# A change to a kernel

A Trainium2 kernel in raw Bass. Each change is traced through the code before it is run; then its result is given, and at the end why.

## The inputs

From the reference program:

~~~python
D_MODEL = 2048
BATCH = 1
SEQ = 256
DEPTH = 1
CHUNK = 64
D_MIX = D_MODEL
NORM_EPS = 1e-6
DSA_WIDTH = D_MIX // 2
DSA_HEAD_DIM = 128
DSA_HEADS = DSA_WIDTH // DSA_HEAD_DIM
IDX_HEADS = 16
IDX_DIM = 64
TOPK_MAX = 256
ROPE_THETA = 10000.0
RWKV_WIDTH = D_MIX - DSA_WIDTH
RWKV_HEAD_DIM = 64
RWKV_HEADS = RWKV_WIDTH // RWKV_HEAD_DIM
DECAY_LORA = 64
AICL_LORA = 64
GATE_LORA = 160
GN_EPS = 64e-5
N_GROUPS = 4
EXPERTS_PER_GROUP = 4
N_EXPERTS = N_GROUPS * EXPERTS_PER_GROUP
TOP_K_IN_GROUP = 2
D_EXPERT = 512
DSA_SPLITS = (DSA_WIDTH, DSA_WIDTH, DSA_WIDTH, IDX_HEADS * IDX_DIM, IDX_DIM, IDX_HEADS)
RWKV_SPLITS = (RWKV_WIDTH, DECAY_LORA, RWKV_WIDTH, RWKV_WIDTH, AICL_LORA, GATE_LORA)
DSA_COLS = sum(DSA_SPLITS)
RWKV_COLS = sum(RWKV_SPLITS)
IN_COLS = DSA_COLS + RWKV_COLS
A_HEADS = 8
A_EXPAND = 128
A_HEAD_V = 128
A_WIDTH = A_HEADS * A_EXPAND
A_CHUNK = 16
B_GROUPS = ((128, 1), (512, 4), (2048, 16))
B_HEADS_PER_GROUP = 4
B_HEAD_DIM = 64
C_WIDTH = 768
def setup_inputs(seed=0):
    out = dict(first_inputs(seed))
    for name, value in second_inputs(seed + 1).items():
        if name != "x":
            out[name + "_2"] = value
    return out
def setup_inputs(seed=0):
    import zlib
    import numpy as np
    out = dict(_drawn_inputs(seed))
    spreads = {}
    factors = {'q_gain': 7.277,
     'k_gain': 8.0,
     'k_k': 22.336,
     'k_a': 3.0,
     'ln_x_w': 6.824,
     'ln_x_b': 26.91,
     'b_route_group': 8.0,
     'b_route_expert': 29.315,
     'rel_bias_2': 49.662,
     'mix_norm_pre_2': 5.194,
     'mix_norm_post_2': 86.251,
     'b_gate_2': 37.926,
     'hgrn_norm_w_2': 53.989,
     'conv_b_2': 64.0,
     'conv_ln_g_2': 200.0,
     'conv_ln_b_2': 200.0,
     'mlp_norm_pre_2': 21.656,
     'mlp_norm_post_2': 88.651,
     'g_ffn': 4.797}
    for name, (base, spread) in spreads.items():
        noise = np.random.default_rng([zlib.crc32(name.encode()), seed]).standard_normal(out[name].shape)
        drawn = base * np.exp(spread * noise) if base else spread * noise
        out[name] = __import__('jax').numpy.asarray(drawn.astype(out[name].dtype))
    for name, factor in factors.items():
        out[name] = (out[name] * factor).astype(out[name].dtype)
    return out
~~~

## The kernel

This version passes the check below. Parts that the changes do not touch are left out, as marked.

~~~python
from contextlib import ExitStack
import numpy as np
import concourse.bass as bass
from concourse import mybir
F32 = mybir.dt.float32
F32R = mybir.dt.float32r
U32 = mybir.dt.uint32
ALU = mybir.AluOpType
ACT = mybir.ActivationFunctionType
AX = mybir.AxisListType
P = 128
D = 2048
S = 256
T = S // P
KT = D // P
RING = 8
FEW = 4
KC = 4
NB = 512
# ... lines 20 to 29 left out
W1 = IN1 // 24
NG, EPG = 4, 4
NE = NG * EPG
FE = 512
# ... lines 34 to 76 left out
    half = width // 2
# ... lines 78 to 109 left out
class Steps:
    def __init__(self, engine, sem):
        self.engine, self.sem, self.n = engine, sem, 0
    def __call__(self, ins):
        self.n += 1
        ins.then_inc(self.sem, 1)
        self.engine.wait_ge(self.sem, self.n)
        return ins
class Ring:
# ... lines 119 to 123 left out
    def packed(self, cols, slots):
        flat = self.buf[:].rearrange("p s k n -> p (s k n)")
        return flat[:, 0:slots * KC * cols].rearrange("p (s k n) -> p s k n", s=slots, n=cols)
    def load(self, sp, slot, src, k, cols=NB, view=None):
# ... lines 128 to 130 left out
    def first(self, sp, src, slots=RING, begin=0, view=None):
# ... lines 132 to 135 left out
    def rest(self, sp, src, iters, body, slots=RING):
        per, base = body // slots, [n - 1 for n in self.loads]
# ... lines 138 to 149 left out
    def used(self, iters, body, slots=RING):
        for n in range(slots):
            self.uses[n] += iters * body // slots
class Split:
# ... lines 154 to 165 left out
    def begin_scalar(self, sc, cols=lambda j: NB):
# ... lines 167 to 171 left out
    def begin_vector(self, ve, cols=lambda j: NB):
# ... lines 173 to 179 left out
    def begin_tensor(self, pe):
        pe.sem_inc(self.half_used, 2)
# ... lines 182 to 189 left out
    def chunks(self, make, engine, i, first, last, cols=lambda j: NB):
# ... lines 191 to 200 left out
    def hi_half(self, sc, j, half, i, cols=NB):
# ... lines 202 to 210 left out
    def hi(self, sc, j, i, cols=NB):
        for half in range(2):
            self.hi_half(sc, j, half, i, cols)
    def lo_half(self, ve, j, half, i, cols=NB):
# ... lines 215 to 218 left out
    def lo(self, ve, j, i, cols=NB):
        for half in range(2):
            self.lo_half(ve, j, half, i, cols)
    def use_half(self, pe, j, half, out, parts, k0, first, last, cols=NB, tiles=T, i=0):
# ... lines 223 to 233 left out
    def use(self, pe, j, i, out, parts, k0, first, last, cols=NB, tiles=T):
        if not self.ready:
            pe.wait_ge(self.act_lo, k0 // KC + 1)
        for half in range(2):
# ... lines 238 to 244 left out
def inverse_root(nc, step, x, y, tmp, asked, rooted):
    step.engine.sem_inc(asked, 1)
# ... lines 247 to 255 left out
class Chip:
    def __init__(self, nc, ctx, dram):
        self.nc, self.dram = nc, dram
        self.psum = ctx.enter_context(nc.psum_tensor("psum", [P, 8, 512], F32))
        self.const = ctx.enter_context(nc.sbuf_tensor("const", [P, MAIN], F32))
        self.ring = Ring(nc, lambda n: ctx.enter_context(nc.semaphore(n)),
                         ctx.enter_context(nc.sbuf_tensor("ring", [P, RING, KC, NB], F32)))
        self.cols = ctx.enter_context(nc.sbuf_tensor("cols", [P, P], F32))
        self.warm = ctx.enter_context(nc.sbuf_tensor("warm", [P, 1], F32))
    def c(self, name):
        at, n = COL[name]
        return self.const[:, at:at + n]
    def warm_root(self):
        self.nc.scalar.activation(self.warm[:], self.c("ones")[:, 0:1], ACT.Sqrt)
class Stage:
    def __init__(self, chip, name):
        self.chip, self.name, self.ctx, self.sems = chip, name, ExitStack(), []
# ... lines 273 to 280 left out
    def sb(self, name, shape, dt=F32):
        return self.ctx.enter_context(self.chip.nc.sbuf_tensor(f"{self.name}_{name}", shape, dt))
    def sem(self, name):
        self.sems.append(self.chip.nc.alloc_semaphore(f"{self.name}_{name}"))
        return self.sems[-1]
    def steps(self, engine, name):
        return Steps(engine, self.sem(name))
CC = {}
# ... lines 289 to 291 left out
    CC[_k] = (_n, _r)
    _n += _r
NPAR = _n
def load_parameters(chip, x, y, sums, zero, first_weights):
    nc, ring, d = chip.nc, chip.ring, chip.dram
    with Stage(chip, "par") as st:
        rows = st.sb("rows", [P, P])
        loaded, rows_in, turned, cleared = (st.sem(n) for n in ("loaded", "rows_in", "turned", "cleared"))
        x_in = [st.sem(f"x_in{t}") for t in range(T)]
        with nc.Block() as block:
# ... lines 302 to 308 left out
            def _(pe):
                for slot in range(RING):
                    pe.sem_inc(ring.free[slot], 1)
                pe.wait_ge(loaded, 16)
                pe.wait_ge(rows_in, 16 * len(CC))
# ... lines 314 to 321 left out
            def _(sc):
                sc.dma_start(chip.const[:], d["consts"][:, 0:MAIN]).then_inc(loaded, 16)
# ... lines 324 to 328 left out
                sc.wait_ge(loaded, 16)
# ... lines 330 to 333 left out
class Normed:
    def __init__(self, chip, st, x, y, sums, out, gain, shift=None):
        self.chip, self.x, self.y, self.sums, self.out, self.gain, self.shift = chip, x, y, sums, out, gain, shift
# ... lines 337 to 340 left out
    def bank(self, g):
        return self.chip.psum[:, 2 + g % 6]
# ... lines 343 to 349 left out
    def scale(self, q):
        at = slice(q * NB, (q + 1) * NB)
        for t in range(T):
            ins = self.chip.nc.vector.tensor_scalar(self.y[:, t, at], self.x[:, t, at], self.rs[:, t:t + 1], None, ALU.mult)
            ins.then_inc(self.scaled, 1)
# ... lines 355 to 362 left out
    def leave_scalar(self, sc, q):
        g = 2 * q
        sc.wait_ge(self.turned, g + 1)
        for k in (2 * g, 2 * g + 1):
            ins = self.chip.nc.scalar.activation(self.out[:, k], self.bank(g)[:, k % 2 * S:(k % 2 + 1) * S], ACT.Identity,
                                                 scale=self.gain[:, k:k + 1],
                                                 bias=0.0 if self.shift is None else self.shift[:, k:k + 1])
        ins.then_inc(self.left, 1)
    def leave_vector(self, ve, q):
        g = 2 * q + 1
        ve.wait_ge(self.turned, g + 1)
        for k in (2 * g, 2 * g + 1):
            ins = self.chip.nc.vector.tensor_scalar(self.out[:, k], self.bank(g)[:, k % 2 * S:(k % 2 + 1) * S],
                                                    self.gain[:, k:k + 1],
                                                    0.0 if self.shift is None else self.shift[:, k:k + 1], ALU.mult, ALU.add)
        ins.then_inc(self.left2, 1)
# ... lines 379 to 395 left out
class Modulation:
    def __init__(self, chip, ctx):
        nc = chip.nc
        self.chip, self.used, self.loaded, self.left, self.start = chip, 0, 0, 0, 0
        self.row = ctx.enter_context(nc.sbuf_tensor("ada_row", [P, NB], F32))
        self.copied, self.stored = (ctx.enter_context(nc.semaphore(f"ada_{n}")) for n in ("copied", "stored"))
        at = CC["c_2"][0]
        self.c = lambda k: chip.cols[:, at + k:at + k + 1].broadcast_to([P, 32])
        self.bank = lambda part: chip.psum[:, 7]
    def source_next(self, i, j):
        return self.source(i, self.SPARE + j)
    def source(self, i, j):
# ... lines 408 to 446 stand in the diff
        self.loaded += RING
    def end(self, upto):
        ring, n = self.chip.ring, (upto - self.start) // RING
        ring.loads, ring.uses = [x + n - 1 for x in self.loads], [x + n for x in self.uses]
    def load(self, sp, upto):
        for j in range(self.loaded, upto):
            self.chip.ring.load(sp, j % RING, self.source(0, 0), self.loads[j % RING] + (j - self.start) // RING)
            self.loaded += 1
    def use(self, pe, n):
        ring, nc = self.chip.ring, self.chip.nc
        for j in range(self.used, self.used + n):
            part, k = divmod(j, KT)
            if k == 0 and part:
                pe.wait_ge(self.copied, part)
            pe.wait_ge(ring.full[j % RING], 16 * (self.uses[j % RING] + (j - self.start) // RING + 1))
            for b in range(4):
                mm = nc.tensor.matmul(self.bank(part)[32 * b:32 * b + 32], self.c(k), ring.buf[:, j % RING, b],
                                      start=(k == 0), stop=(k == KT - 1))
            mm.then_inc(ring.free[j % RING], 1)
        self.used += n
    def leave(self, sc):
        last = self.left * KT + KT - 1
        sc.wait_ge(self.chip.ring.free[last % RING], self.uses[last % RING] + (last - self.start) // RING + 2)
        self.row_out(sc)
    def row_out(self, sc):
        part, nc = self.left, self.chip.nc
        if part:
            sc.wait_ge(self.stored, 16 * part)
        nc.scalar.copy(self.row[:], self.bank(part)).then_inc(self.copied, 1)
        sc.wait_ge(self.copied, part + 1)
        to = self.chip.dram["mod"][0, part * D:(part + 1) * D].rearrange("(b n) -> b n", n=NB)
# ... lines 478 to 481 left out
def rwkv(chip, mixT, ada, next_weights):
    nc, d, bank = chip.nc, chip.dram, chip.psum
# ... lines 484 to 491 left out
    half = lambda i: slice(H * i, H * i + H)
    heads = lambda a: a.rearrange("p t (h c) -> p t h c", h=RH)
    with Stage(chip, "rw") as st:
# ... lines 495 to 502 left out
        part = lambda i, n=1: pool_[:, 2048 * i:2048 * (i + n)]
# ... lines 504 to 518 left out
        flat = lambda a: a.rearrange("p t n -> p (t n)")
# ... lines 520 to 538 left out
        at = lambda r0, a, n: d["proj1"][r0:r0 + S, DSA_COLS + a:DSA_COLS + a + n].rearrange("(t p) n -> p t n", p=P)
        mu_of = lambda a, n: row(d["rwkv_shift_mix"][:, a:a + n])
        with nc.Block() as block:
# ... lines 542 to 579 left out
            def _(ve):
# ... lines 581 to 588 left out
                ve.sem_inc(mixed, 1)
# ... lines 590 to 596 left out
                ve.sem_inc(asked, 1)
# ... lines 598 to 614 left out
                ve.sem_inc(exps, 1)
# ... lines 616 to 678 left out
            def _(sc):
# ... lines 680 to 701 left out
                for dst, sign in ((fall, -1.0), (grow[:], 1.0)):
                    for t in range(T):
                        ins = nc.scalar.activation(two(dst)[:, t], c4[:, t], ACT.Exp, scale=sign)
                    ins.then_inc(act, 1)
# ... lines 706 to 731 left out
            def _(pe):
# ... lines 733 to 794 left out
                pe.wait_ge(ada.copied, 4)
# ... lines 796 to 932 left out
        with nc.Block() as block:
# ... lines 934 to 941 left out
            def _(ve):
# ... lines 943 to 957 left out
                ve.sem_inc(ready, 1)
# ... lines 959 to 975 left out
    ring, bank = chip.ring, chip.psum
# ... lines 977 to 1032 left out
def normed_parts(chip, name, x, y, parts, gain, ada, inputs):
    nc, bank = chip.nc, chip.psum
    with Stage(chip, name) as st:
        mean, scale, tmp = st.sb("mean", [P, T]), st.sb("scale", [P, T]), st.sb("tmp", [P, T])
        summed, dve, asked, rooted, scaled, turned, hi_made, lo_made = (
            st.sem(n) for n in ("summed", "dve", "asked", "rooted", "scaled", "turned", "hi_made", "lo_made"))
        groups = KT // 2
        src = lambda k: bank[:, k // 2 % 4, k % 2 * S:(k % 2 + 1) * S]
        with nc.Block() as block:
# ... lines 1042 to 1046 left out
            def _(sc):
                for t in range(T):
                    nc.scalar.activation(y[:, t], x[:, t], ACT.Square, accum_out=mean[:, t:t + 1]).then_inc(summed, 1)
                root(nc, mean[:], scale[:], asked, rooted)
                for g in range(groups):
                    sc.wait_ge(turned, g + 1)
                    for k in (2 * g, 2 * g + 1):
                        ins = nc.scalar.activation(parts[0][:, k], src(k), ACT.Identity, scale=gain[:, k:k + 1])
                    ins.then_inc(hi_made, 1)
            @block.vector
            def _(ve):
                step = Steps(ve, dve)
                ve.wait_ge(summed, T)
# ... lines 1060 to 1063 left out
                for g in range(groups):
                    ve.wait_ge(hi_made, g + 1)
                    for k in (2 * g, 2 * g + 1):
                        ins = nc.vector.scalar_tensor_tensor(parts[1][:, k], src(k), gain[:, k:k + 1],
                                                             parts[0][:, k].bitcast(F32), ALU.mult, ALU.subtract)
                    ins.then_inc(lo_made, 1)
# ... lines 1070 to 1081 left out
class Routing:
    def __init__(self, ctx, nc):
        sb = lambda n, s, dt=F32: ctx.enter_context(nc.sbuf_tensor(f"rt_{n}", s, dt))
# ... lines 1085 to 1102 left out
def route(chip, y, rt, back, gain, ada, inputs, source):
    nc, d, bank = chip.nc, chip.dram, chip.psum
    N = NG + NE
    with Stage(chip, "route") as st:
# ... lines 1107 to 1115 left out
        size, rank, of = st.sb("size", [P, NG]), st.sb("rank", [P, NG]), st.sb("of", [P, NG, NG])
# ... lines 1117 to 1119 left out
        (w_hi, w_lo, made, copied, turned, dve, gone, exps, picked, counted, slotted, weighed,
         backs, gathered, hi_made, lo_made) = (
            st.sem(n) for n in ("w_hi", "w_lo", "made", "copied", "turned", "dve", "shifted",
# ... lines 1123 to 1129 left out
        with nc.Block() as block:
# ... lines 1131 to 1135 left out
            def _(pe):
# ... lines 1137 to 1142 left out
                pe.wait_ge(copied, 1)
# ... lines 1144 to 1151 left out
                    nc.tensor.matmul(bank[:, 2, 0:NG], chip.c("ones"), pick[:, t], start=(t == 0), stop=(t == T - 1))
                nc.tensor.matmul(bank[:, 2, NG:2 * NG], mask("rt_ahead"), pick[:, 0], start=True, stop=True)
                nc.tensor.matmul(bank[:, 2, 2 * NG:3 * NG], chip.c("ones"), pick[:, 0], start=True, stop=False)
# ... lines 1155 to 1157 left out
                pe.wait_ge(ada.copied, 6)
# ... lines 1159 to 1277 left out
def experts(chip, x1, rt, back, he, sums, ada, mod, modc, squares, source, next_weights):
    nc, ring, bank, d = chip.nc, chip.ring, chip.psum, chip.dram
# ... lines 1280 to 1282 left out
    base = lambda s: n_up + s * one
    rank = lambda s: ROUNDS[s][0]
    tiles = lambda s: T if rank(s) == 0 else 1
# ... lines 1286 to 1288 left out
    with Stage(chip, "moe") as st:
# ... lines 1290 to 1295 left out
        act_done, he_done, turned, heT_hi, heT_lo, added, placed, returned = (
# ... lines 1297 to 1303 left out
        flat = lambda k: bank[:, 4 + k].rearrange("p (k s) -> p k s", k=2)
        one_tile = bank[:, 4].rearrange("p (k s) -> p k s", k=KC)
        with nc.Block() as block:
# ... lines 1307 to 1315 left out
            def _(pe):
# ... lines 1317 to 1322 left out
                def down(s, j0, ended=None):
                    pe.wait_ge(heT_lo, s + 1)
                    for b in range(4):
# ... lines 1326 to 1329 left out
                        split.use(pe, j0 + b, 0, lambda t, b=b: bank[0:rows(s), low(s, b) + t], he_parts(s), 0, True, True,
                                  tiles=tiles(s))
# ... lines 1332 to 1472 left out
    nc, ring, bank, d = chip.nc, chip.ring, chip.psum, chip.dram
    flat = act[:].rearrange("p (t k) s -> p t (k s)", t=T)
# ... lines 1475 to 1481 left out
    base = lambda e: n_up + e * one
    at = lambda i, e, step, first: i * (per * step) + (e * step + first)
# ... lines 1484 to 1493 left out
        act_done, he_done, turned, heT_hi, heT_lo, added = (
            st.sem(n) for n in ("act_done", "he_done", "turned", "heT_hi", "heT_lo", "added"))
        weight, squares, warm = st.sb("weight", [P, D]), st.sb("squares", [P, T, D // NB]), st.sb("warm", [P, 1])
        ss, rs, nt = (st.sb(n, [P, T]) for n in ("ss", "rs", "nt"))
        rows_in, dve, squared, asked, rooted, summed, stored = (
            st.sem(n) for n in ("rows_in", "dve", "squared", "asked", "rooted", "summed", "stored"))
# ... lines 1500 to 1673 left out
        mm = nc.tensor.transpose(bank[:, q * P:(q + 1) * P], x, ident)
# ... lines 1675 to 1677 left out
class Ticks:
    def __init__(self, *parts):
        self.now, self.parts = 0, [[part, next(part)] for part in parts]
    def __call__(self):
        for item in self.parts:
            while item[1] is not None and item[1] <= self.now:
                item[1] = next(item[0], None)
        self.now += 1
    def rest(self):
        while any(due is not None for _, due in self.parts):
            self()
# ... lines 1689 to 1701 left out
        self.chip = chip
# ... lines 1703 to 1726 left out
    def vector(self, ve):
        nc, step = self.chip.nc, Steps(ve, self.dve)
        yield 0
        step(nc.vector.memset(self.tab[BUCKETS:BUCKETS + 1], NEG))
        yield 2
        ve.wait_ge(self.tab_in, 32)
        step(nc.vector.tensor_copy(self.tabw, over(self.tab[:], 2, P)))
        ve.sem_inc(self.wide, 1)
        for h in range(BH):
            yield 4 + h
            ve.wait_ge(self.made, h + 1)
            nc.vector.tensor_copy(self.vec[:, h], self.chip.psum[:, 4 + h % 4, 0:BVEC]).then_inc(self.vecs, 1)
# ... lines 1739 to 1742 left out
        self.chip, self.start, self.stored = chip, start, stored
        self.acc = yT[:, GH + 2:GH + 2 + CT]
# ... lines 1745 to 1764 left out
        for x, at in ((self.a, self.C0), (self.g, self.C0 + CW)):
            sp.dma_start(x, d["proj2"][:, at:at + CW].rearrange("(t p) n -> p t n", p=P)).then_inc(self.ag_in, 16)
    def tensor(self, pe, bias):
        chip, nc, bank = self.chip, self.chip.nc, self.chip.psum
# ... lines 1769 to 1784 left out
                mm = nc.tensor.matmul(bank[:, 7, n * S:n * S + S], chip.c("ones"), (self.acc, self.sq)[n][:, c],
                                      start=(c == 0), stop=(c == CT - 1))
            mm.then_inc(self.summed, 1)
    def scalar(self, sc):
        nc, bank = self.chip.nc, self.chip.psum
# ... lines 1790 to 1803 left out
    def vector(self, ve):
        nc, bank, acc, step = self.chip.nc, self.chip.psum, self.acc, Steps(ve, self.dve)
        yield self.start - 6
        step(nc.vector.memset(self.uT[:, :, 0:self.PAD], 0.0))
        ve.wait_ge(self.turned, 1)
        step(nc.vector.tensor_copy(self.tapT.rearrange("p c k -> p (c k)"), bank[:, 7, 0:CT * CK]))
        yield self.start + 4
        ve.wait_ge(self.sig, 1)
        nc.vector.tensor_tensor(self.a, self.a, self.g, ALU.mult).then_inc(self.glu, 1)
        n, done = step.n, CT // 2
        for j in range(CK):
            for half in range(2):
                yield self.start + self.TAPS + 2 * j + half
                if j == 0:
                    ve.wait_ge(self.left, done)
                else:
                    ve.wait_ge(self.dve, n - 1)
                for c in range(half * done, half * done + done):
                    x, w = self.uT[:, c, j:j + S], self.tapT[:, c, j:j + 1]
                    if j == 0:
                        ins = nc.vector.tensor_scalar(acc[:, c], x, w, self.col("conv_b_2")[:, c:c + 1], ALU.mult, ALU.add)
                    else:
                        ins = nc.vector.scalar_tensor_tensor(acc[:, c], x, w, acc[:, c], ALU.mult, ALU.add)
                ins.then_inc(self.dve, 1)
                n += 1
        yield self.end
        step.n = n
        ve.wait_ge(self.dve, n)
        ve.sem_inc(self.centred, 1)
        yield self.end + 2
        ve.wait_ge(self.summed, 1)
        step(nc.vector.tensor_scalar(self.mean, bank[:, 7, 0:S], 1.0 / CW, None, ALU.mult))
        step(nc.vector.tensor_tensor(acc[:], acc[:], over(self.mean, 1, CT), ALU.subtract))
        yield self.end + 3
        step(nc.vector.tensor_tensor(self.sq, acc[:], acc[:], ALU.mult))
        ve.sem_inc(self.centred, 1)
        yield self.end + 6
        ve.wait_ge(self.summed, 2)
        step(nc.vector.tensor_scalar(self.var, bank[:, 7, S:2 * S], 1.0 / CW, 1e-6, ALU.mult, ALU.add))
        inverse_root(nc, step, self.var, self.rs, self.nt, self.asked, self.rooted)
        yield self.end + 7
        step(nc.vector.tensor_tensor(acc[:], acc[:], over(self.rs, 1, CT), ALU.mult))
        ve.sem_inc(self.ready, 1)
# ... lines 1847 to 1850 left out
        self.chip, self.yT, self.start, self.stored = chip, yT, start, stored
# ... lines 1852 to 1859 left out
        self.at, self.at01 = tiled(rooms.flat(2 * W, GH * T * P), P), tiled(rooms.slot(0, 0, GH * P), P)
# ... lines 1861 to 1872 left out
        self.turns = [([x[:, t, g * P:(g + 1) * P] for g in (2 * i, 2 * i + 1) for t in range(T)], dst[:, 2 * i:2 * i + 2])
                      for x, dst in ((self.af, self.z), (self.aq, self.qT)) for i in range(GH // 2)]
        self.after = start + self.FIRST + self.EACH * self.LEVELS
# ... lines 1876 to 1885 left out
        part = lambda j: d["proj2"][:, j * GW:(j + 1) * GW].rearrange("(t p) n -> p t n", p=P)
# ... lines 1887 to 1898 left out
        nc, bank = self.chip.nc, self.chip.psum
        for g, (src, _) in enumerate(self.turns):
# ... lines 1901 to 1941 left out
        nc, bank, step = self.chip.nc, self.chip.psum, Steps(sc, self.act)
# ... lines 1943 to 1993 left out
        nc, bank, step = self.chip.nc, self.chip.psum, Steps(ve, self.dve)
        at_, n = CC["hgrn_lb_logits_2"]
        logits = self.chip.cols[:, at_:at_ + n]
        e, lb, la, l1, kT, pre, suf, qh, kh, at = (self.e, self.lb, self.la, self.l1, self.kT, self.pre, self.suf, self.qh,
                                                   self.kh, self.at)
# ... lines 1999 to 2085 left out
class DilatedAttention:
    EACH = 5
    def __init__(self, chip, st, rooms, yT, start, stored):
        self.chip, self.yT, self.start, self.stored = chip, yT, start, stored
# ... lines 2090 to 2102 left out
        self.turns = [([x[:, t, i * P:(i + 1) * P] for i in (2 * g, 2 * g + 1) for t in range(T)], dst[:, 2 * g:2 * g + 2])
                      for x, dst in ((self.q, self.qT), (self.k, self.kT)) for g in range(BW // P // 2)]
# ... lines 2105 to 2109 left out
        part = lambda j: d["proj2"][:, 4 * GW + j * BW:4 * GW + (j + 1) * BW].rearrange("(t p) n -> p t n", p=P)
# ... lines 2111 to 2121 left out
        chip, nc, bank, n3 = self.chip, self.chip.nc, self.chip.psum, len(GROUPS)
# ... lines 2123 to 2125 left out
        for g, (src, _) in enumerate(self.turns):
# ... lines 2127 to 2170 left out
    def scalar(self, sc):
        nc, bank, n3 = self.chip.nc, self.chip.psum, len(GROUPS)
# ... lines 2173 to 2176 left out
        for m, (t, s) in enumerate(self.items):
# ... lines 2178 to 2188 left out
            for b in range((n3 * (t + 1) + 3) // 4):
                w = min(4, n3 * (t + 1) - 4 * b)
                ins = nc.scalar.copy(self.probT[:, 4 * b:4 * b + w].rearrange("p i n -> p (i n)"), bank[:, 6 + b, 0:w * P])
            ins.then_inc(self.pt_left, 1)
# ... lines 2193 to 2196 left out
    def vector(self, ve):
        nc, bank, n3, step = self.chip.nc, self.chip.psum, len(GROUPS), Steps(ve, self.dve)
        for m, (t, s) in enumerate(self.items):
            keys = (t + 1) * P
            yield self.item(m)
            if m == 0:
                ve.wait_ge(self.bias_in, 32)
            ve.wait_ge(self.lg, m + 1)
            if m >= 2:
                ve.wait_ge(self.expd, m - 1)
            b, x = self.bias[t].rearrange("p (g s) n -> p g s n", g=n3)[:, :, s], self.logit[:, m % 2, :, 0:keys]
            step(nc.vector.scalar_tensor_tensor(x[:, 0:2], bank[:, 4].rearrange("p (g n) -> p g n", g=2)[:, :, 0:keys],
                                                BD ** -0.5, b[:, 0:2], ALU.mult, ALU.add))
            step(nc.vector.scalar_tensor_tensor(x[:, 2], bank[:, 5, 0:keys], BD ** -0.5, b[:, 2], ALU.mult, ALU.add))
            nc.vector.tensor_reduce(self.most[:, m % 2], x, AX.XY, ALU.max, negate=True).then_inc(self.masked, 1)
            yield self.item(m) + 2
            ve.wait_ge(self.expd, m + 1)
            step(nc.vector.reciprocal(self.total[:, m % 2], self.total[:, m % 2]))
            p = self.prob[:, m % 2, :, 0:keys]
            nc.vector.tensor_scalar(p, p, self.total[:, m % 2], None, ALU.mult).then_inc(self.normd, 1)
# ... lines 2217 to 2222 left out
class Merge:
    def __init__(self, chip, st, rooms, yT, part, post):
        self.chip, self.yT, self.post = chip, yT, post
        self.at = slice(part * D, (part + 1) * D)
# ... lines 2227 to 2233 left out
        (self.used, self.taken, self.dve, self.turned, self.m_hi, self.m_lo, self.row_in, self.rows_in, self.row_made,
         self.squared, self.left) = (
            st.sem(f"mg_{n}") for n in ("used", "taken", "dve", "turned", "m_hi", "m_lo", "row_in", "rows_in", "row_made",
# ... lines 2237 to 2239 left out
    def gates(self, sp, i):
        for b in range(3):
            sp.dma_start(self.gate[i % 2][b], gate_rows(self.chip.dram, b * ROUNDS2 + i)).then_inc(self.gates_in[i % 2], 16)
def second_mixers(chip, x1, yT, gain, shift, sums, squares, weights, next_weights):
    nc, ring, d, bank = chip.nc, chip.ring, chip.dram, chip.psum
    n_in = len(BLOCKS)
    body = (WO0 + ROUNDS2) * KC
    cols = lambda j: W2 if j < n_in * KC else NB
# ... lines 2248 to 2250 left out
    with Stage(chip, "mx") as st:
# ... lines 2252 to 2257 left out
        rooms.work = early.enter_context(nc.sbuf_tensor("mx_work", [P, n_work], F32))
# ... lines 2259 to 2266 left out
        da = DilatedAttention(chip, st, rooms, yT, hg.after + 16, in_dram)
# ... lines 2268 to 2270 left out
        with nc.Block() as block:
            @block.sync
            def _(sp):
                tick = Ticks(rows_.sync(sp), conv.sync(sp), hg.sync(sp, rows_), da.sync(sp, hg))
                for j in range(body):
# ... lines 2276 to 2282 left out
                    if c == 0 and i == 0:
                        sp.wait_ge(da.ov_left, items)
# ... lines 2285 to 2309 left out
            def _(pe):
                tick = Ticks(rows_.tensor(pe), conv.tensor(pe, rows_), hg.tensor(pe, conv), da.tensor(pe, hg))
# ... lines 2312 to 2325 left out
                def product(j, i, q, half):
# ... lines 2327 to 2329 left out
                    if i == 0:
# ... lines 2331 to 2333 left out
                        if first and b == 2:
                            pe.wait_ge(da.ov_left, items)
                    elif first:
                        pe.wait_ge(mg.used, 3 * (i - 1) + b + 1)
                    split.use_half(pe, j, half, lambda t: bank[:, of_span(b).start + t], split.parts, RANGES[q] * KC,
                                   first, last)
                def last_product(j, b, c, half):
                    if b == half == 0:
                        pe.wait_ge(mg.m_lo, c + 1)
                    if c == half == 0:
                        pe.wait_ge(mg.used, 3 * ROUNDS2 - 2 + min(b, 2))
# ... lines 2345 to 2374 left out
            def _(sc):
                tick = Ticks(conv.scalar(sc), hg.scalar(sc), da.scalar(sc))
# ... lines 2377 to 2397 left out
                nc.scalar.copy(ones2[:], chip.c("ones")[0:33, :]).then_inc(b_hi, 1)
# ... lines 2399 to 2402 left out
                for j in range(body):
                    n, c = divmod(j, KC)
                    g = n - n_in + 1
                    for half in range(2):
# ... lines 2407 to 2417 left out
                        for q, r in enumerate(RANGES):
                            if half == 1 and j == ABC0 * KC - 3 + q + q // 2:
                                split.done(sc, (ABC0 - 1) * KC + r)
                                sc.wait_ge(*((hg.left2, GH // 2) if r < 2 else (conv.finished, CT)))
                                if r == 2:
                                    sc.wait_ge(da.ov_left, items)
# ... lines 2424 to 2440 left out
            def _(ve):
                tick = Ticks(rows_.vector(ve), conv.vector(ve), hg.vector(ve), da.vector(ve))
                step = Steps(ve, mg.dve)
                def product(i, b):
                    x = mg.gate[i % 2][b]
                    nc.vector.tensor_tensor(x, x, bank[:, of_span(b)], ALU.mult).then_inc(mg.used, 1)
# ... lines 2447 to 2457 left out
                for j in range(body):
                    n, c = divmod(j, KC)
                    g, i = n - n_in + 1, n - ABC0
                    for half in range(2):
# ... lines 2462 to 2477 left out
                        if 0 < i <= ROUNDS2 and c == 0:
# ... lines 2479 to 2482 left out
                            else:
                                x = mg.gate[(i - 1) % 2]
                                ve.wait_ge(mg.used, 3 * i)
# ... lines 2486 to 2488 left out
                        if 0 < i <= ROUNDS2 and c == 2 and half == 0:
                            ve.wait_ge(mg.m_hi, 2 * i)
                            for h in range(2):
                                ks = slice(4 * (i - 1) + 2 * h, 4 * (i - 1) + 2 * h + 2)
                                ins = nc.vector.tensor_tensor(mg.parts[1][:, ks], mg.wide(bank[:, 6 + h]),
                                                              mg.parts[0][:, ks].bitcast(F32), ALU.subtract)
                            ins.then_inc(mg.m_lo, 1)
# ... lines 2496 to 2506 left out
class SparseAttention:
    A, B, C, E = 46, 68, 104, 156
    def __init__(self, chip, st, pool, lent, qkT, mixT, in_dram):
        self.chip, self.mixT, self.in_dram = chip, mixT, in_dram
# ... lines 2511 to 2515 left out
        at = 3 * T * AW
# ... lines 2517 to 2649 left out
    def scalar(self, sc):
# ... lines 2651 to 2663 left out
        for t in range(T):
            for h2 in range(IH // 2):
                yield self.score_tick(t, h2) + 1
                sc.wait_ge(self.scored, n + 1)
                if n >= 2:
                    sc.wait_ge(self.added, n - 1)
# ... lines 2670 to 2735 left out
    def vector(self, ve):
# ... lines 2737 to 2740 left out
        tick = self.A
# ... lines 2742 to 2754 left out
        ve.sem_inc(self.ready, 1)
        step(nc.vector.memset(self.work, NEG))
        def score(t, h2):
            n = t * (IH // 2) + h2
            ve.wait_ge(self.relued, n + 1)
            for j in range(2):
# ... lines 2761 to 2765 left out
                else:
                    nc.vector.scalar_tensor_tensor(a, x, w[:, t, h:h + 1], a, ALU.mult, ALU.add).then_inc(self.added, 1)
                    ve.wait_ge(self.added, n + 1)
# ... lines 2769 to 2793 left out
        tick = self.C + 12
# ... lines 2795 to 2799 left out
        for a in range(2):
            for t in range(T):
# ... lines 2802 to 2808 left out
                for _ in self.rotate(step, by_head(self.rot[:, a, t], NH), x, self.cs[:, :, t], NH, HD // 2,
                                     by_head(tmp[:, 0, 0:AW // 2], NH)):
                    tick += 1
                    yield tick
            ve.sem_inc(self.ready, 1)
# ... lines 2814 to 2833 left out
def first_stream(chip, pool, sums, qkT, actT, gain, weights, dst, first_row, ada, next_weights):
    nc, ring, d, bank = chip.nc, chip.ring, chip.dram, chip.psum
    blocks = len(BLOCKS1)
    body = blocks * KC
    rows = dst[first_row:first_row + S].rearrange("(t p) (b n) -> b p t n", p=P, n=W1)
    pair = lambda n: slice(n % 2 * T, n % 2 * T + T)
    tiles = lambda a: a.rearrange("p (t n) -> p t n", t=T)
    flat = ring.buf[:].rearrange("p s k n -> p (s k n)")
    with Stage(chip, "in1") as st:
        split = Split(st, ring, actT, body, slots=FEW, width=W1, view=ring.packed(W1, FEW))
        norm = Normed(chip, st, tiles(pool[:, 0:T * D]), tiles(pool[:, T * D:]), sums, actT, gain)
        out = st.sb("out", [P, 2, T, W1])
        evicted, zeroed, conditioned = (st.sem(n) for n in ("evicted", "zeroed", "conditioned"))
        stored = [st.sem(f"stored{n}") for n in range(2)]
        def in_dram(engine, n):
            for q in range(2):
# ... lines 2850 to 2856 stand in the diff
                tick = Ticks(da.sync(sp), ada.spare_sync(sp))
                sp.dma_start(d["proj1"][0:1, DSA_COLS:IN1], qkT[0:1, 0:RW_COLS]).then_inc(zeroed, 16)
                ring.first(sp, weights, FEW, 3, split.view)
                for j in range(body):
                    tick()
                    m = j + FEW
                    if m < body:
                        ring.load(sp, m % FEW, weights(0, m), ring.loads[m % FEW] + m // FEW, W1, split.view)
                    tick()
                tick.rest()
# ... lines 2867 to 2873 stand in the diff
                in_dram(sp, blocks)
            @block.tensor
            def _(pe):
                tick = Ticks(da.tensor(pe), ada.spare_tensor(pe))
                split.begin_tensor(pe)
                norm.tensor(pe)
                for j in range(body):
                    n, c = divmod(j, KC)
                    for half in range(2):
                        if c == half == 0 and n >= 2:
                            pe.wait_ge(evicted, n - 1)
                        if n == 0 and half == 0:
                            pe.wait_ge(split.act_lo, c + 1)
                        split.use_half(pe, j, half, lambda t: bank[:, pair(n).start + t, 0:W1], split.parts, c * KC,
                                       c == half == 0, c == KC - 1 and half == 1, W1)
                        tick()
                tick.rest()
            @block.scalar
            def _(sc):
                tick = Ticks(da.scalar(sc), ada.spare_scalar(sc))
# ... lines 2894 to 2897 left out
                for j in range(2):
                    split.hi(sc, j, 0, W1)
                norm.parts_hi(sc, split)
                at, n = CC["c_2"]
                nc.scalar.activation(chip.cols[:, at:at + n], chip.cols[:, at:at + n], ACT.Silu).then_inc(conditioned, 1)
                for j in range(body):
                    n, c = divmod(j, KC)
                    for half in range(2):
                        if j + 2 < body:
                            split.hi_half(sc, j + 2, half, 0, W1)
                        if c == half == 0 and n > 0:
                            store(n - 1)
                        if c == KC - 1 and half == 1:
                            split.done(sc, j)
                            if n >= 2:
                                sc.wait_ge(stored[n % 2], 16 * (n // 2))
                            nc.scalar.copy(out[:, n % 2], bank[:, pair(n), 0:W1]).then_inc(evicted, 1)
                        tick()
                tick.rest()
# ... lines 2917 to 2923 stand in the diff
                norm.parts_lo(ve, split, lambda: split.lo(ve, 0, 0, W1), lambda: split.lo(ve, 1, 0, W1))
                for j in range(body):
                    for half in range(2):
                        if j + 2 < body:
                            split.lo_half(ve, j + 2, half, 0, W1)
# ... lines 2929 to 2935 stand in the diff
    up = d["w_e_up"][0].rearrange("e (c k p) n -> e c p k n", p=P, k=KC)
    down = d["w_e_down"][0].rearrange("e (k p) (b n) -> e b p k n", p=P, n=NB)
    def staggered(i, j, n_up, per):
        one = n_up + KC
        m, q = i * per + (j - n_up) // one, (j - n_up) % one
        if isinstance(i, int) and m < 0:
            return True, 0, j
        if isinstance(i, int) and m == SLICES - 1:
            return False, m, q
        return (True, m + 1, q) if q < n_up else (False, m, q - n_up)
    def expert(kind, e, q):
        return (gate, up, down)[kind][bass.ds(e, 1), q].rearrange("b p k n -> (b p) k n")
    win2, w_gate = weight_blocks(d["w_in_2"][0], W2), weight_blocks(d["w_gate_2"][0], NB)
# ... lines 2949 to 2951 left out
    def stream(i, j):
        n, c = divmod(j, KC)
# ... lines 2954 to 2968 left out
def program(nc, d):
    src = load_order(d)
    with ExitStack() as ctx:
        chip = Chip(nc, ctx, d)
        gain = lambda n: chip.cols[:, CC[n][0]:CC[n][0] + KT]
        actT = ctx.enter_context(nc.sbuf_tensor("actT", [P, KT, S], F32))
        ada = Modulation(chip, ctx)
        with Stage(chip, "pro") as st:
            pool, qkT, sums0 = st.sb("pool", [P, 2 * T * D]), st.sb("qkT", [P, 2 * NH * S]), st.sb("sums", [P, T, 1])
            tiles = lambda n: pool[:, n * T * D:(n + 1) * T * D].rearrange("p (t n) -> p t n", t=T)
# ... lines 2979 to 2982 left out
        x1 = ctx.enter_context(nc.sbuf_tensor("x1", [P, T, D], F32))
# ... lines 2984 to 2987 left out
        with ExitStack() as moe:
            rt = Routing(moe, nc)
            y = actT[:].rearrange("p (t k) s -> p t (k s)", t=T)
            with Stage(chip, "rin") as rin:
                inputs = RouteInputs(chip, rin)
                normed_parts(chip, "norm_ffn", x1, y, rt.parts, gain("g_ffn"), ada, inputs)
                he, sums = y[:, 0, 0:T * FE].rearrange("p (t n) -> p t n", t=T), y[:, 1]
# ... lines 2995 to 3037 left out
~~~

## The check

Each version is built for the chip and then run in the instruction-level simulator with its race detector on. The run must end, and the outputs must be finite and agree with the reference within bounds. A version can fail by a data race, a semaphore race, a deadlock, NaN or inf, wrong values, a read of memory that it has not written, or a refusal by the build. The simulator fills memory that was never written with NaN and refuses most reads of bytes that still belong to an earlier tile.

## Change 1, to the kernel above

~~~diff
--- before.py
+++ after.py
@@ -408,39 +408,108 @@
         part, k = divmod(self.loaded + j, KT)
         w = self.chip.dram["w_ada_2"][0]
         return w[k * P:(k + 1) * P, part * D:(part + 1) * D].rearrange("p (b n) -> p b n", n=NB)
-    SPARE = 48
-    def spares(self, st, tiles, conditioned):
-        self.tiles, self.conditioned = tiles, conditioned
+    SPARE, BY_VECTOR = 48, (0, 2)
+    def spares(self, st, tiles):
+        self.tiles = tiles
         self.filled, self.spent = [st.sem(f"filled{n}") for n in range(2)], st.sem("spent")
+        self.base = self.used
     def spare_tick(self, j):
         return 9 + 15 * j // 4
+    def by_vector(self, j):
+        return j // KT in self.BY_VECTOR
+    def sums(self, st):
+        self.acc = st.sb("acc", [P, 2, NB])
+        self.weighed, self.summed, self.added = (st.sem(f"c_{n}") for n in ("weighed", "summed", "added"))
     def spare_sync(self, sp):
+        turns = {True: 0, False: 0}
+        of = []
         for j in range(self.SPARE):
-            yield max(0, self.spare_tick(j - 2) + 1)
+            yield max(0, self.spare_tick(j - 2) + 2)
             if j >= 2:
-                sp.wait_ge(self.spent, j - 1)
-            sp.dma_start(self.tiles[j % 2], self.source(0, j)).then_inc(self.filled[j % 2], 16)
+                sp.wait_ge(*of[j - 2])
+            v = self.by_vector(j)
+            turns[v] += 1
+            of.append((self.weighed if v else self.spent, turns[v]))
+            if v:
+                part, q = divmod(j, KT)
+                b, c = divmod(q, KC)
+                w = self.chip.dram["w_ada_2"][0]
+                src = w[c * KC * P:(c + 1) * KC * P, part * D + b * NB:part * D + (b + 1) * NB]
+                sp.dma_start(self.tiles[j % 2], src.rearrange("(k p) n -> p k n", p=P)).then_inc(self.filled[j % 2], 16)
+            else:
+                self.spare_load(sp, j)
+    def spare_vector(self, ve, conditioned):
+        nc, at, n = self.chip.nc, CC["c_2"][0], 0
+        blocks = 0
+        for j in range(self.SPARE):
+            if not self.by_vector(j):
+                continue
+            b, c = divmod(j % KT, KC)
+            acc = self.acc[:, blocks % 2]
+            for half in range(2):
+                yield self.spare_tick(j) + half
+                if j == half == 0:
+                    ve.wait_ge(conditioned, 1)
+                if half == 0:
+                    ve.wait_ge(self.filled[j % 2], 16 * (j // 2 + 1))
+                    if c == 0 and blocks >= 2:
+                        ve.wait_ge(self.summed, blocks - 1)
+                for k in (2 * half, 2 * half + 1):
+                    w, m = self.tiles[j % 2][:, k], self.chip.cols[:, at + c * KC + k:at + c * KC + k + 1]
+                    if c == k == 0:
+                        ins = nc.vector.tensor_scalar(acc, w, m, None, ALU.mult)
+                    else:
+                        ve.wait_ge(self.added, n)
+                        ins = nc.vector.scalar_tensor_tensor(acc, w, m, acc, ALU.mult, ALU.add)
+                    ins.then_inc(self.added, 1)
+                    n += 1
+            ve.wait_ge(self.added, n)
+            ve.sem_inc(self.weighed, 1)
+            if c == KC - 1:
+                blocks += 1
+    def spare_load(self, sp, j):
+        sp.dma_start(self.tiles[j % 2], self.source(0, j)).then_inc(self.filled[j % 2], 16)
+    def spare_use(self, pe, j):
+        nc, (part, k) = self.chip.nc, divmod(self.base + j, KT)
+        if k == 0 and part:
+            pe.wait_ge(self.copied, part)
+        pe.wait_ge(self.filled[j % 2], 16 * (j // 2 + 1))
+        for b in range(4):
+            mm = nc.tensor.matmul(self.bank(part)[32 * b:32 * b + 32], self.c(k), self.tiles[j % 2][:, b],
+                                  start=(k == 0), stop=(k == KT - 1))
+        mm.then_inc(self.spent, 1)
     def spare_tensor(self, pe):
-        nc = self.chip.nc
+        blocks, n = 0, 0
         for j in range(self.SPARE):
-            part, k = divmod(j, KT)
-            yield self.spare_tick(j)
-            if j == 0:
-                pe.wait_ge(self.conditioned, 1)
-            if k == 0 and part:
+            part, q = divmod(j, KT)
+            if not self.by_vector(j):
+                yield self.spare_tick(j)
+                self.spare_use(pe, j)
+                continue
+            b, c = divmod(q, KC)
+            n += 1
+            if c < KC - 1:
+                continue
+            yield self.spare_tick(j) + 4
+            if b == 0 and part:
                 pe.wait_ge(self.copied, part)
-            pe.wait_ge(self.filled[j % 2], 16 * (j // 2 + 1))
-            for b in range(4):
-                mm = nc.tensor.matmul(self.bank(part)[32 * b:32 * b + 32], self.c(k), self.tiles[j % 2][:, b],
-                                      start=(k == 0), stop=(k == KT - 1))
-            mm.then_inc(self.spent, 1)
+            pe.wait_ge(self.weighed, n)
+            self.chip.nc.tensor.matmul(self.bank(part)[32 * b:32 * b + 32], self.chip.c("ones")[:, 0:32],
+                                       self.acc[:, blocks % 2], start=True, stop=True).then_inc(self.summed, 1)
+            blocks += 1
     def spare_scalar(self, sc):
+        turns = {True: 0, False: 0}
         for part in range(self.SPARE // KT):
-            yield self.spare_tick(part * KT + KT - 1) + 1
-            sc.wait_ge(self.spent, part * KT + KT)
+            v = part in self.BY_VECTOR
+            turns[v] += 1
+            yield self.spare_tick(part * KT + KT - 1) + (5 if v else 1)
+            if v:
+                sc.wait_ge(self.summed, 4 * turns[v])
+            else:
+                sc.wait_ge(self.spent, KT * turns[v])
             self.row_out(sc)
-    def spared(self):
-        self.used = self.loaded = self.SPARE
+    def spared(self, n):
+        self.used = self.loaded = self.base + n
     def begin(self):
         ring = self.chip.ring
         self.loads, self.uses, self.start = list(ring.loads), list(ring.uses), self.loaded
@@ -2850,7 +2919,8 @@
                 engine.wait_ge(stored[q], 16 * ((n + 1 - q) // 2))
         da = SparseAttention(chip, st, pool, flat[:, FEW * KC * NB:], qkT, actT, in_dram)
         ada.spares(st, (st.sb("spare", [P, 4, NB])[:],
-                        flat[:, FEW * KC * W1:FEW * KC * W1 + 4 * NB].rearrange("p (b n) -> p b n", n=NB)), conditioned)
+                        flat[:, FEW * KC * W1:FEW * KC * W1 + 4 * NB].rearrange("p (b n) -> p b n", n=NB)))
+        ada.sums(st)
         with nc.Block() as block:
             @block.sync
             def _(sp):
@@ -2867,7 +2937,7 @@
                 for n in range(FEW):
                     ring.loads[n] += body // FEW - 1
                     split.done(sp, body - FEW + n)
-                sp.wait_ge(ada.spent, ada.SPARE)
+                sp.wait_ge(ada.weighed, KT * len(ada.BY_VECTOR))
                 sp.wait_ge(da.ov_left, len(da.pairs))
                 ring.first(sp, next_weights)
                 sp.wait_ge(zeroed, 16)
@@ -2917,7 +2987,7 @@
                 store(blocks - 1)
             @block.vector
             def _(ve):
-                tick = Ticks(da.vector(ve))
+                tick = Ticks(da.vector(ve), ada.spare_vector(ve, conditioned))
                 norm.factors(ve)
                 for q in range(KC):
                     norm.scale(q)
@@ -2929,7 +2999,7 @@
                         tick()
                 tick.rest()
         ring.used(1, body, FEW)
-        ada.spared()
+        ada.spared(ada.SPARE)
 def load_order(d):
     win, wout = weight_blocks(d["w_in"][0], W1), weight_blocks(d["w_out"][0], NB)
     gate = d["w_e_gate"][0].rearrange("e (c k p) n -> e c p k n", p=P, k=KC)
~~~

### Trace

1. The hunks, in order.
- `spares` loses `conditioned` and gains `self.base = self.used`. `BY_VECTOR = (0, 2)` is new. `sums` adds SBUF `acc` [P, 2, NB] and the semaphores `weighed`, `summed`, `added`.
- `spare_sync`: the tick moves to +2, the slot wait becomes `of[j - 2]`, and vector trips load a [512 rows, 512 columns] block of `w_ada_2` into `tiles[j % 2]`.
- `spare_vector` is new: it accumulates into `acc`.
- `spare_load` and `spare_use` hold the old load and matmuls, without the `conditioned` wait.
- `spare_tensor`: parts 0 and 2 take one ones-matmul per block into PSUM bank 7.
- `spare_scalar` waits on `summed` or `spent`. `spared` takes `n`.
- `first_stream`: calls `ada.sums(st)`, the final sync wait becomes `weighed >= 32`, vector ticks `spare_vector`, and `spared(48)` is called.

2. Indices and counts. KT = 16, so j = 0..15 and 32..47 are vector trips and j = 16..31 are tensor trips. The class starts with `used = 0`. `source_next` uses `self.SPARE + j`, which fits `loaded = 0` at this point, and the old `spared` set 48. With base 0, `spared(48)` gives 48 again, and `divmod(self.base + j, KT)` equals the old `divmod(j, KT)`. Totals: `weighed` 32, `spent` 16, `summed` 8, `added` 128.

3. Arithmetic. At j = 5, part 0, b = 1, c = 1: rows 512..1023, columns 512..1023, viewed as [128, 4, 512], the tile's shape. Sub-tile k holds row 512 + 128k + p, and the scalar is `cols[:, at + 4 + k]`, the same column that `self.c(4 + k)` gave the old matmul for those rows. After c = 3, `acc[p, n]` holds the sum over 16 k-tiles. `ones[:, 0:32]` as lhsT sums over p into 32 partitions starting at 32b. That is the layout the old matmul left. At j = 47, part 2, b = 3, c = 3: columns 4096 + 1536 onward, inside part 2. The values agree up to summation order.

4. PSUM flags. Each ones-matmul has `start=True, stop=True` on its own quadrant of bank 7. The Trainium skill, "PSUM — Partial Sum Buffer", states that the first flag clears bits only on the quadrants written and leaves the data. The four quadrants therefore survive together until `row_out` copies them.

5. Reuse of the tiles. Is a tile overwritten while it is read? `of[j]` is `(weighed, j + 1)` for j ≤ 15, `(spent, j - 15)` for 16..31, and `(weighed, j - 15)` for 32..47. So j = 2 waits for `weighed >= 1`, j = 17 for `weighed >= 16`, j = 18 for `spent >= 1`, j = 33 for `spent >= 16`, j = 34 for `weighed >= 17`. Each names the reader of trip j − 2. `ve.sem_inc(self.weighed, 1)` follows `ve.wait_ge(self.added, n)`, so all four reads have completed. Readers wait for `filled[j % 2] >= 16 * (j // 2 + 1)`, with one DMA in flight per semaphore.

6. The chain on `acc`. Every accumulate waits for `added >= n`, the count of earlier instructions. The `c == k == 0` write has no such wait, but the previous trip ended on that wait. Against the PE read: block 2 waits for `summed >= 1`, block 4 (j = 32) for `summed >= 3`, block 7 for `summed >= 6`; each is the matmul of block − 2, on the same half of `acc`. PE waits for `weighed >= n` with n = 4 at j = 3, 16 at j = 15, 20 at j = 35, 32 at j = 47. The first write of each half is a plain `tensor_scalar`, so no unwritten byte is read.

7. The removed wait. PE no longer waits on `conditioned` and reads `cols` first at j = 16. Vector waits for `conditioned >= 1` at j = 0, and PE has passed `weighed >= 4` at j = 3. The Silu write is ordered before the PE read through that chain.

8. Bank 7 between PE and scalar. Part 0's copy waits for `summed >= 4`, part 1's for `spent >= 16`, part 2's for `summed >= 8`. PE waits for `copied >= 1` at j = 16 and `copied >= 2` at j = 35. Both directions are closed. Ticks: `spare_tick(15) = 65`, so the last part-0 matmul is at tick 69 and the copy at tick 70, while `spare_tick(16) = 69` puts the `copied >= 1` wait at PE tick 69, directly after that matmul. Does this form a cycle? PE stops inside its tick 69, after `use_half` of j = 34, half 1. Scalar must reach tick 70, at j = 35, half 0. Before it come `hi_half(36, 1)` and `hi_half(37, 0)`, which need buffers released by PE's j = 34 half 1 and possibly j = 35 half 0.

9. That needs care. `begin_tensor` does `pe.sem_inc(self.half_used, 2)`, and scalar makes `split.hi` for j = 0 and j = 1 up front: four halves, against a credit of 2. In the passing code scalar issues `hi_half(j + 2, half)` in trip (j, half). In the old code the copy was at scalar tick 66 and PE's wait at tick 69, so PE was free to run ahead. Now scalar's tick 70 comes after `hi_half(sc, 37, 0)`. If the split buffer holds two chunks, that half waits for PE's use of (35, 0), which PE issues only after tick 69 returns. PE waits for `copied`, scalar waits for PE: a cycle. If it holds three chunks, the wait is for (34, 0), already issued. The bodies of `hi_half` and `use_half` are left out. The printed credit suggests the depth: with credit 2 and four prologue halves, either two halves are made in `begin_scalar` without a wait, or the wait is offset. The count does not settle it.

10. Other scalar work before tick 70. At j = 35, c = 3; `split.done` and the eviction come at half 1, after tick 70. The weight ring has FEW = 4 slots: chunk 37 is loaded once slot 1 (chunk 33) is free, which is earlier. On sync, chunk 37's load is in trip j = 33, after sync tick 66; the j = 17 spare wait (`weighed >= 16`) is at tick 67 and vector gives it at its tick 66. `da.tensor` precedes `spare_tensor` in `Ticks`. `da.scalar` items up to tick 70 (phase `B = 68`) run before the copy; the score item is yielded at `score_tick + 1`, tick 69, and waits on `scored`, so it needs PE tick 68, already issued. The end of part 1 is safer: copy at tick 126, PE wait at tick 144.

11. End of the block. The sync wait on `spent >= 48` is replaced by `weighed >= 32`, which covers the last read of the ring-backed tile at j = 47. The PE reads of trips 16..31 are covered by the j = 32 and 33 waits. `ring.first` overwrites nothing in use.

12. Legality and space. `acc` adds 4 KiB per partition; the total cannot be formed. All vector operands are fp32 SBUF starting at partition 0.

13. Weighing. Data, counts and buffer reuse all close on printed lines. The riskiest point is `pe.wait_ge(self.copied, part)` at tick 69 against the copy at scalar tick 70. The printed loop shows a one-tick lead as the normal pattern: scalar's eviction and score items depend on PE one tick earlier, and a ring of four slots with a lookahead of two leaves slack. No printed line makes scalar's trip (35, 0) wait for PE's trip (35, 0), and the copy's own wait, `summed >= 4`, is met by the matmul issued just before PE stops. The forecast is a pass, with a deadlock at this point as the main alternative.

Verdict before the run: it passes the check (chance of passing: 62 in 100).

### Result

The version deadlocked.

~~~text
DeadlockException: Deadlock detected!
simulate(): machine quiescent with 10 timeline(s) still parked — deadlock:
  Core 0: ACT waits for PE, PE waits for ACT.
  The program has branches, so an instruction said to be still to come may never run.
  Core 0: ACT is stuck at I-3591 (TensorCopy, kernel.py:209): in1_half_used (Sem126) is 37 and must be >= 38. PE I-1461 (Matmult, kernel.py:231) would add 1, but comes 16 instructions after I-1444, where PE is stuck; 60 more instructions would add to it.
  Core 0: PE is stuck at I-1444 (EventSemaphore, just before kernel.py:478): ada_copied (Sem116) is 0 and must be >= 1. ACT I-3593 (TensorCopy, kernel.py:544) would add 1, but comes 1 instruction after I-3591, where ACT is stuck; 5 more instructions would add to it.
  Core 0: SP is stuck at I-240 (DMACopy, kernel.py:130): slot3_free (Sem111) is 9 and must be >= 10. PE I-1477 (Matmult, kernel.py:231) would add 1, but comes 30 instructions after I-1444, where PE is stuck; 87 more instructions would add to it.
  Core 0: DVE is stuck at I-4581 (TensorTensor, kernel.py:217): in1_hi_done (Sem124) is 74 and must be >= 75. ACT I-3591 (TensorCopy, kernel.p
~~~

## Trying a fix

Step 9 found the cycle: ACT, at I-3591, needs `in1_half_used` 38 and has 37; PE, at I-1444, needs `ada_copied` 1 and has 0. The `+ 5` puts ACT's copy behind that half. A repair must copy at tick 69, when PE's block matmul is already issued.

~~~diff
--- before.py
+++ after.py
@@ -503,5 +503,5 @@
             v = part in self.BY_VECTOR
             turns[v] += 1
-            yield self.spare_tick(part * KT + KT - 1) + (5 if v else 1)
+            yield self.spare_tick(part * KT + KT - 1) + (4 if v else 1)
             if v:
                 sc.wait_ge(self.summed, 4 * turns[v])
~~~

ACT now copies at tick 69, after `hi_half(36, 1)`, which the run got past. Its `summed >= 4` comes from the matmul PE issues before it waits for `copied`. Part 2's copy moves to tick 189, beside its last matmul. No count or byte changes. The risks are a hidden race or space-free fault in the later trips, parts 1 and 2, which the run never reached; their printed counts close, so a pass is favoured. Chance of passing: 80 in 100.

The patched version passed the check.

The pass confirms the cure in the simulator, parts 1 and 2 included; the patched version was not run on a chip. It gives up the one tick between the last block's matmul and its copy. "A repair must copy at tick 69" is too strong: moving PE's wait later would also break the cycle. "which the run never reached" is false of the loads: sync had issued trips 16 and 17, at ticks 63 and 67.

## Why change 1 failed

The bodies of `hi_half` and `use_half` are left out, so the rule is read from the counts in the message and the printed loops: `hi_half(j + 2, 0)` waits for PE's use of (j, 0); the message does not show what half 1 waits for. Before the change, the copy at scalar tick 66 came ahead of PE's wait at 69, and that protected these lines. Both engines block on semaphores that only the other can raise, so a chip would hang too.

The trace in hindsight. Step 9 stated the exact cycle but left the buffer's depth open, because it set the credit of 2 against four halves. The message settles it: 37 after 35 chunks means that `half_used` rises once per chunk, so the credit is two chunks. Step 13 then dismissed the cycle with "No printed line makes scalar's trip (35, 0) wait for PE's trip (35, 0)". That closed on absence, and it took FEW = 4, the depth of the weight ring, as slack for the split buffer, which is a different buffer. The one-tick lead that step 13 called normal is scalar waiting for PE's earlier work; it gives no support to PE waiting for work that scalar issues a tick later. The eviction is not an example of such a lead either: scalar evicts in trip (j, 1), the same trip in which PE finishes the block. The printed lines leaned to depth two: a prologue of `for j in range(2)` around `split.hi`, lookahead `j + 2`, and `pe.sem_inc(self.half_used, 2)`. More telling, the change moved the copy from before PE's wait to after it. A PE wait whose producer sits at a later scalar tick than the wait should have led the forecast; the patched version puts both at tick 69.

To carry over. When tick offsets of interleaved side work move, compare the tick of each cross-engine wait with its producer's. Every wait that the producing engine meets before the producer must be satisfiable without work that the waiter issues after its own wait. A producer at a later tick is the place to look first: it is safe only if no main-loop wait ahead of it, such as a buffer release, needs the waiter's later work.
